# A change to a kernel

A Trainium2 kernel in raw Bass. Each change is traced through the code before it is run; then its result is given, and at the end why.

## The inputs

From the reference program:

~~~python
D_MODEL = 1024
BATCH = 1
SEQ = 512
DEPTH = 1
MLA_HEADS = 8
MLA_NOPE = 64
MLA_ROPE = 32
MLA_V = 64
MLA_QK = MLA_NOPE + MLA_ROPE
MLA_Q_RANK = 384
MLA_KV_RANK = 256
ROPE_THETA = 10000.0
NSA_HEADS = 8
NSA_KV_HEADS = 2
NSA_GROUP = NSA_HEADS // NSA_KV_HEADS
NSA_HEAD_DIM = 64
N_BRANCH = 3
CMP_BLOCK = 32
CMP_STRIDE = 16
CMP_HIDDEN = 128
SEL_BLOCK = 64
SEL_TOP_N = 16
WINDOW = 512
FORCE_SCORE = 1e4
REL_BUCKETS = 32
REL_MAX_DIST = 128
D_FF = 4 * D_MODEL
Q_BLOCK = 128
SEL_Q_BLOCK = 64
EPS = 1e-6
MLA_OUT = MLA_HEADS * MLA_V
NSA_OUT = NSA_HEADS * NSA_HEAD_DIM
MIX_WIDTH = MLA_OUT + NSA_OUT
IN_SPLIT_SIZES = (MLA_Q_RANK, MLA_KV_RANK, MLA_ROPE, NSA_HEADS * NSA_HEAD_DIM,
                  2 * N_BRANCH * NSA_KV_HEADS * NSA_HEAD_DIM, N_BRANCH * NSA_HEADS)
D_IN = sum(IN_SPLIT_SIZES)
kernel_name = "hymba_mla_nsa_hybrid_block"
_drawn_inputs = setup_inputs
def setup_inputs(seed: int = 0) -> dict:
    key = jax.random.key(seed)
    ks = jax.random.split(key, 21)
    L = DEPTH
    def nrm(k, shape, scale):
        return jax.random.normal(k, shape, jnp.float32) * scale
    def gain(k, shape):
        return 1.0 + 0.01 * jax.random.normal(k, shape, jnp.float32)
    return {
        "x": nrm(ks[0], (BATCH, SEQ, D_MODEL), 1.0),
        "ln1_g": gain(ks[1], (L, D_MODEL)),
        "w_in": nrm(ks[2], (L, D_MODEL, D_IN), D_MODEL ** -0.5),
        "mla_cq_norm_g": gain(ks[3], (L, MLA_Q_RANK)),
        "mla_ckv_norm_g": gain(ks[4], (L, MLA_KV_RANK)),
        "mla_w_uq": nrm(ks[5], (L, MLA_Q_RANK, MLA_HEADS * MLA_QK), MLA_Q_RANK ** -0.5),
        "mla_w_ukv": nrm(ks[6], (L, MLA_KV_RANK, MLA_HEADS * (MLA_NOPE + MLA_V)), MLA_KV_RANK ** -0.5),
        "mla_q_gain": gain(ks[7], (L, MLA_QK)),
        "mla_k_gain": gain(ks[8], (L, MLA_QK)),
        "nsa_q_gain": gain(ks[9], (L, NSA_HEAD_DIM)),
        "nsa_k_gain": gain(ks[10], (L, N_BRANCH, NSA_HEAD_DIM)),
        "nsa_cmp_pe": nrm(ks[11], (L, 2, CMP_BLOCK, NSA_HEAD_DIM), 0.1),
        "nsa_cmp_w1": nrm(ks[12], (L, 2, CMP_BLOCK * NSA_HEAD_DIM, CMP_HIDDEN), (CMP_BLOCK * NSA_HEAD_DIM) ** -0.5),
        "nsa_cmp_w2": nrm(ks[13], (L, 2, CMP_HIDDEN, NSA_HEAD_DIM), CMP_HIDDEN ** -0.5),
        "rel_bias": nrm(ks[14], (REL_BUCKETS, NSA_HEADS), 0.5),
        "grp_norm_mla": gain(ks[15], (L, MLA_OUT)),
        "grp_norm_nsa": gain(ks[16], (L, NSA_OUT)),
        "w_o": nrm(ks[17], (L, MIX_WIDTH, D_MODEL), MIX_WIDTH ** -0.5),
        "ln2_g": gain(ks[18], (L, D_MODEL)),
        "w_up": nrm(ks[19], (L, D_MODEL, D_FF), D_MODEL ** -0.5),
        "w_down": nrm(ks[20], (L, D_FF, D_MODEL), D_FF ** -0.5),
    }
def setup_inputs(seed=0):
    import zlib
    import numpy as np
    out = dict(_drawn_inputs(seed))
    spreads = {}
    factors = {'ln1_g': 4.749,
     'mla_cq_norm_g': 8.0,
     'mla_ckv_norm_g': 7.623,
     'mla_q_gain': 8.0,
     'mla_k_gain': 8.0,
     'nsa_q_gain': 8.0,
     'nsa_k_gain': 8.0,
     'grp_norm_mla': 8.0,
     'grp_norm_nsa': 8.0,
     'ln2_g': 7.643}
    for name, (base, spread) in spreads.items():
        noise = np.random.default_rng([zlib.crc32(name.encode()), seed]).standard_normal(out[name].shape)
        drawn = base * np.exp(spread * noise) if base else spread * noise
        out[name] = __import__('jax').numpy.asarray(drawn.astype(out[name].dtype))
    for name, factor in factors.items():
        out[name] = (out[name] * factor).astype(out[name].dtype)
    return out
~~~

## The kernel

This version passes the check below. Parts that the changes do not touch are left out, as marked.

~~~python
from contextlib import ExitStack
import concourse.bass as bass
import numpy as np
from concourse import mybir
F32 = mybir.dt.float32
F32R = mybir.dt.float32r
ALU = mybir.AluOpType
ACT = mybir.ActivationFunctionType
AX = mybir.AxisListType
P = 128
D_MODEL, SEQ, D_FF = 1024, 512, 4096
NT = SEQ // P
KD = D_MODEL // P
HEADS = 8
NOPE, ROPE, QK, VD = 64, 32, 96, 64
Q_RANK, KV_RANK = 384, 256
HD = 64
CMP_BLOCK, CMP_STRIDE, CMP_HIDDEN = 32, 16, 128
N_CMP = SEQ // CMP_STRIDE - 1
NC = 32
# ... lines 21 to 25 left out
IN_BLOCKS = {
    "cq": [(0, Q_RANK)],
    "ckv": [(Q_RANK, KV_RANK + ROPE)],
    "nq": [(Q_RANK + KV_RANK + ROPE, HEADS * HD)],
# ... lines 30 to 34 left out
RAW, RING = 3, 5
def weight_pieces():
    out = []
    def add(what, count, width, split=True, first=0):
        out.extend((what, i, width, split) for i in range(first, count))
    add("cq", 4, 2 * BLOCK_COLS["cq"])
    add("ckv", 4, 2 * BLOCK_COLS["ckv"])
    add("uq", Q_RANK // P, HEADS * QK)
    add("ukv", KV_RANK // P, HEADS * (NOPE + VD))
# ... lines 44 to 52 stand in the diff
            add(("down", half, c), UP_HALF // 2, 1024)
    return out
PIECES = weight_pieces()
# ... lines 56 to 60 left out
FAR_LEAST = CMP_STRIDE * (NC - 1) + CMP_BLOCK - 1
# ... lines 62 to 66 left out
    def mark(self, key=0):
        self.count += self.step
        self.known[self.name, key] = self.count
        return self.sem, self.step
    def at(self, key=0):
        return self.sem, self.known.get((self.name, key), self.step)
UNITS = [("mla", t, h) for t in range(NT) for h in range(HEADS)]
N_MLA = len(UNITS)
for _b, _t in (("sel", 3), ("win", 3), ("sel", 2), ("win", 2), ("cmp", 3), ("sel", 1), ("cmp", 2), ("win", 1), ("cmp", 1),
               ("sel", 0), ("win", 0), ("cmp", 0)):
    UNITS += [(_b, _t, h) for h in range(1 if _b == "cmp" else HEADS)]
OUTS = list(dict.fromkeys(u[0:2] for u in UNITS))
QK_ROWS = [(b, t) for b in ("uq", "ukv") for t in range(NT)]
TURN_AT = {2: QK_ROWS[-2], 5: QK_ROWS[-1]}
PARTS = [o for o in OUTS if o[0] in ("win", "cmp")]
# ... lines 82 to 84 left out
WO_AT = {}
for _n, _u in enumerate(WO_UNITS):
    WO_AT.setdefault(_u, []).append((*WO_JOBS[_n // 2], _n % 2))
# ... lines 88 to 94 stand in the diff
ROW_END = [unit_of(r, 3) for r in range(len(ROWS))]
PAIR_KEYS = {ROW_END[8 + t] + 1: t for t in range(NT)}
PAIR_QUERIES = {25: 3, N_MLA + 13: 2, N_MLA + 23: 1, N_MLA + 43: 0}
# ... lines 98 to 101 left out
DENSE += [("wo", *job) for job in WO_JOBS]
# ... lines 103 to 119 left out
for _m, _n in enumerate(SPLITS[RING:]):
# ... lines 121 to 124 left out
    if _what == "wo":
        SPLIT_AT_UNIT.setdefault(N_MLA + WO_SPLIT[PIECES[_n][1]], []).append(_n)
    elif _g == ("wo", 0, NT - 1, 1):
        SPLIT_AT_UNIT.setdefault(N_MLA + 58, []).append(_n)
    elif _g in (("nq", NT - 1), ("nkv", NT - 1)):
        SPLIT_AT_UNIT.setdefault(1 + unit_of(ROWS.index(_g), PIECES[SPLITS[_m]][1]), []).append(_n)
    elif _g in _early:
# ... lines 132 to 137 stand in the diff
for _name, _n in (("ident", P), ("mask", SEQ), ("rope", NT * 64), ("g_q", QK), ("g_k", QK), ("g_nq", HD), ("g_nk", 3 * HD),
                  ("pe", 2 * CMP_BLOCK // 2), ("w2", 2 * HD), ("rel", HEADS)):
    if _name == "rel":
# ... lines 141 to 144 left out
def build(nc, a, out, known):
    with ExitStack() as ctx:
        base = (nc.sbuf_base + 63) // 64 * 64
        top = [base]
        def place(name, cols, dt=F32, at=None, parts=P):
            off = top[0] if at is None else at
            if at is None:
                top[0] += cols * 4
            assert off + cols * 4 <= nc.sbuf_usable_end, (name, off)
            return nc.alloc_sbuf_tensor_at(name, [parts, cols], dt, offset=off)[:, :]
# ... lines 155 to 183 left out
        raw_row = raw_all.rearrange("p (b n) -> p b n", b=2)
# ... lines 185 to 187 left out
        o_nsa = place("o_nsa", 2 * 512).rearrange("p (b n) -> p b n", b=2)
# ... lines 189 to 195 left out
        o_mla = place("o_mla", NT * 512, at=r_mla).rearrange("p (t n) -> p t n", t=NT)
        gain_row = place("gain_row", D_MODEL, at=r_mla, parts=1)
        c_row = place("c_row", NT * (Q_RANK + KV_RANK), at=r_mla + 4096).rearrange("p (t n) -> p t n", t=NT)
        r_mk = r_mla + NT * HEADS * P * 4
        gain_c = place("gain_c", Q_RANK + KV_RANK, at=r_mk)
        onehot = place("onehot", VEC, at=r_mk + 2560, parts=33)
        bias_vec = place("bias_vec", VEC, at=r_mk + 2560 + VEC * 4, parts=8)
# ... lines 203 to 206 left out
        ln2_row = place("ln2_row", 2 * D_MODEL, at=r_mk).rearrange("p (b n) -> p b n", b=2)
        ln2_sq = place("ln2_sq", D_MODEL, at=r_mk + 8192)
        qk_row = place("qk_row", 2 * HEADS * QK, at=r_nsa).rearrange("p (b n) -> p b n", b=2)
        qk_out = place("qk_out", HEADS * QK, at=r_nsa + 6144)
        qk_sq = place("qk_sq", HEADS * QK, at=r_nsa + 9216)
        rope_t = place("rope_t", HEADS * ROPE, at=r_temp)
# ... lines 213 to 219 stand in the diff
        kc_sq = place("kc_sq", HD, at=r_mk + 16128, parts=64)
        r_mv = r_mk + 16384
        gain_grp = place("gain_grp", D_MODEL, at=r_mv)
# ... lines 223 to 228 stand in the diff
        a_hi = place("a_hi", UP_HALF * SEQ, F32R, at=r_mla).rearrange("p (f s) -> p f s", f=UP_HALF)
        a_lo = place("a_lo", UP_HALF * SEQ, F32R, at=r_mla + UP_HALF * SEQ * 4).rearrange("p (f s) -> p f s", f=UP_HALF)
        relu_b = place("relu_b", 2 * 512, at=r_work).rearrange("p (b n) -> p b n", b=2)
        sq_b = place("sq_b", 2 * 512, at=r_work + 4096).rearrange("p (b n) -> p b n", b=2)
        def const(name, parts=P):
            at, n = CONST_AT[name]
            return consts[0:parts, at:at + n]
        ident = const("ident")
        rope = const("rope").rearrange("p (t n) -> p t n", t=NT)
# ... lines 238 to 248 left out
        ss_mix, rs_mix = stat(2 * NT), stat(2 * NT)
        pe_col, kc_ss, kc_rs = stat(2), stat(1), stat(1)
        ones = stat(P)[0:1, :]
        banks = [psum(f"bank{i}") for i in range(8)]
        D, T, S, O = banks[0:2], banks[2:4], banks[4:6], banks[6:8]
        TD = T + D
# ... lines 255 to 263 left out
        dense_done, turned = signal("dense_done"), signal("turned")
# ... lines 265 to 267 left out
        probs, relu_done, a_hi_done = signal("probs"), signal("relu_done"), signal("a_hi_done")
        act_pt, exp_small = signal("act_pt"), signal("exp_small")
        summed, scaled, turn_lo = signal("summed"), signal("scaled"), signal("turn_lo")
        lows, dve_pt, o_used = signal("lows"), signal("dve_pt"), signal("o_used")
        mixed_last = signal("mixed_last")
        dve_step, x2_done, sq_done, a_lo_done = signal("dve_step"), signal("x2_done"), signal("sq_done"), signal("a_lo_done")
        y_done = signal("y_done")
        rsqrt_done, pool_step, roped = signal("rsqrt_done"), signal("pool_step"), signal("roped")
        o_summed, mix_done = signal("o_summed"), signal("mix_done")
        vec_dram = nc.dram_tensor("bias_by_distance", [HEADS, VEC], F32, kind="Internal").ap()
        def bank_of(kind, key):
            return known.get(("bank", kind, key), 0)
# ... lines 280 to 325 left out
        def _(pool):
# ... lines 327 to 341 left out
            pool.tensor_scalar(const("g_q"), const("g_q"), -float(QK) ** -0.5, 1.0, ALU.mult, ALU.mult).then_inc(*pool_step.mark("gq"))
            pool.tensor_scalar(const("g_nq"), const("g_nq"), -float(HD) ** -0.5, 1.0, ALU.mult, ALU.mult).then_inc(*pool_step.mark("gnq"))
            pool.wait_ge(*pool_step.at("gq"))
            for name, tab in (("g_q", tab_q), ("g_k", tab_k)):
# ... lines 346 to 353 left out
                ins.then_inc(*pool_step.mark(name))
# ... lines 355 to 360 left out
            ins.then_inc(*pool_step.mark("kr"))
            def head_rsqrt(name, t):
# ... lines 363 to 365 left out
                pool.tensor_tensor(rs, ss, half_neg, ALU.pow).then_inc(*rsqrt_done.mark((name, t)))
            def rotate(name, t):
# ... lines 368 to 370 left out
                tmp = rope_t.rearrange("p (h n) -> p h n", h=HEADS)
# ... lines 372 to 378 left out
                ins.then_inc(*pool_step.mark(("rot", name, t)))
                pool.wait_ge(*pool_step.at(("rot", name, t)))
                pool.wait_ge(*dve_step.at(("gain", name, t)))
                pool.tensor_tensor(fin[:, :, NOPE:QK], fin[:, :, NOPE:QK], tmp, ALU.add).then_inc(*roped.mark((name, t)))
# ... lines 383 to 393 left out
            for b in ("nq", "nkv"):
                for t in range(NT):
                    j = t % 2
                    n = 8 if b == "nq" else 4
# ... lines 398 to 403 stand in the diff
                               ).then_inc(*biasc_in.mark(h))
            pool.dma_start(gain_grp, a["gain_grp"]).then_inc(*gaing_in.mark())
            def mix_row_of(g, t):
                pool.wait_ge(*squares.at(("mix", g, t)))
                at = g * NT + t
                rsqrt(("mix", g, t), rs_mix[:, at:at + 1], ss_mix[:, at:at + 1], 512)
                i = MIXES.index((g, t))
                if (g, t) == (1, 0):
                    return
# ... lines 413 to 419 stand in the diff
            def sum_branches(kind, t):
# ... lines 421 to 436 stand in the diff
            for kind in ("win", "cmp"):
                sum_branches(kind, 1)
# ... lines 439 to 441 left out
            mix_row_of(1, 1)
            ln2_rsqrt(3)
            ln2_rsqrt(2)
            mix_row_of(1, 0)
# ... lines 446 to 448 left out
        def _(act):
            act.dma_start(ident, a["consts"][:, 0:P]).then_inc(*ident_in.mark())
            def split_hi(n):
                m, width = SPLIT_AT[n], PIECES[n][2]
                act.wait_ge(*raw_in[n % RAW].at(n))
                if m >= RING:
                    act.wait_ge(*used_by(SPLITS[m - RING]))
                act.activation(w_hi[:, m % RING, 0:width], raw[:, n % RAW, 0:width], ACT.Copy).then_inc(*hi_done.mark(n))
# ... lines 457 to 459 left out
            def to_hi(key, dst, cols, width):
                act.wait_ge(*turned.at(key))
                src = TD[bank_of("T", key)][:, 0:cols * width].rearrange("p (k s) -> p k s", k=cols)
                if key[0] == "mix":
                    src = backwards(src)
                act.activation(dst, src, ACT.Copy).then_inc(*turn_hi.mark(key))
# ... lines 466 to 517 left out
            def turned_out(name, t, half):
                key = (name, t, half)
                act.wait_ge(*turned.at(key))
                src = TD[bank_of("T", key)][0:QK, :].rearrange("p (h s) -> p h s", h=4)
                if name == "uq":
                    src = backwards(src)
                dst = m_q[0:QK, t, 4 * half:4 * half + 4, :] if name == "uq" else m_k[0:QK, 4 * half:4 * half + 4, t * P:(t + 1) * P]
                act.activation(dst, src, ACT.Copy).then_inc(*copied.mark(("turned", key)))
            for i, (name, t) in enumerate(QK_ROWS):
# ... lines 527 to 529 left out
                src = [D[bank_of("D", (name, t, c))][:, 0:4 * w].rearrange("p (h n) -> p h n", h=4) for c in range(2)]
# ... lines 531 to 571 left out
            def row_in(key):
# ... lines 573 to 587 left out
                if b == "nq":
                    act.activation(square, bank, ACT.Square).then_inc(*squares.mark(key))
                    act.activation(raw_row[:, j, :], bank, ACT.Copy).then_inc(*copied.mark(key))
                else:
                    src = bank.rearrange("p (b v n) -> p b v n", b=2, v=2)
                    two_b = lambda r: r[:, 0:256].rearrange("p (b n) -> p b n", b=2)
                    act.activation(two_b(square), src[:, :, 0, :], ACT.Square).then_inc(*squares.mark(key))
                    act.activation(n_v[:, t, :, :], src[:, :, 1, :], ACT.Copy).then_inc(*copied.mark(("nv", t)))
                    act.activation(two_b(raw_row[:, j, :]), src[:, :, 0, :], ACT.Copy).then_inc(*copied.mark(key))
# ... lines 597 to 601 left out
            def pair_his(n):
                if n in PAIR_KEYS:
# ... lines 604 to 606 left out
                    act.wait_ge(*dve_step.at(("turned", ("nkv", t))))
# ... lines 608 to 611 left out
                if n in PAIR_QUERIES:
                    t = PAIR_QUERIES[n]
                    dst = q_pairs[t % 2]
                    if n >= N_MLA:
                        act.wait_ge(*(mixed.at(N_MLA - 1) if t == 2 else scores.at(UNITS.index(("win", t + 2, HEADS - 1)))))
                    act.wait_ge(*dve_step.at(("turned", ("nq", t))))
# ... lines 618 to 620 left out
            for n in range(N_MLA):
# ... lines 622 to 628 left out
                if n - 1 in ROW_END:
                    row_in(ROWS[ROW_END.index(n - 1)])
                for m in SPLIT_AT_UNIT.get(n, ()):
                    split_hi(m)
            def top_taps(t):
                act.wait_ge(*turned.at(("taps", t)))
                bank = TD[bank_of("T", ("taps", t))][:, 0:2 * P].rearrange("p (j s) -> p j s", j=2)
                for i in range(2):
# ... lines 637 to 643 stand in the diff
                act.activation(square, src, ACT.Square, accum_out=ss_mix[:, g * NT + t:g * NT + t + 1]).then_inc(*squares.mark(("mix", g, t)))
            for n in range(N_MLA, N_MLA + 3):
                if (n - 3) % 2 == 0:
# ... lines 647 to 661 left out
            for n in range(N_MLA, last + 6):
# ... lines 663 to 671 left out
                if u in (6, 8, 10, 12):
                    act.wait_ge(*o_used.at(("mla", u // 2 - 3)))
# ... lines 674 to 682 left out
                if done >= N_MLA and (done < last) and UNITS[done][0] == "cmp" and UNITS[done][1] > 0:
                    t = UNITS[done][1]
                    act.wait_ge(*o_summed.at(("cmp", t)))
# ... lines 686 to 697 left out
            act.wait_ge(*o_used.at(("cmp", 0)))
# ... lines 699 to 720 left out
        def _(dve):
# ... lines 722 to 729 left out
            def to_lo(key, dst, hi, cols):
                dve.wait_ge(*turn_hi.at(key))
                src = TD[bank_of("T", key)][:, 0:cols * P].rearrange("p (k s) -> p k s", k=cols)
                if key[0] == "mix":
                    src = backwards(src)
# ... lines 735 to 763 left out
                dve.tensor_copy(bias_vec[:, lo:hi], TD[bank_of("T", ("vec", j))][0:8, 0:hi - lo]).then_inc(*dve_step.mark(f"vec{j}"))
# ... lines 765 to 808 left out
            def head_rows(name, t):
# ... lines 810 to 827 left out
                dve.tensor_tensor(fin, row, tab[:, t, 0:QK].unsqueeze(1).to_broadcast([P, HEADS, QK]),
                                  ALU.mult).then_inc(*dve_step.mark(("gain", name, t)))
# ... lines 830 to 840 left out
            def low_unit(n):
# ... lines 842 to 847 left out
                if kind == "cmp":
# ... lines 849 to 851 left out
                    dve.tensor_tensor(s.rearrange("p (g n) -> p g n", g=2), bank[:, 0:256].rearrange("p (g n) -> p g n", g=2),
                                      bias_c[:, t, :, :], ALU.add).then_inc(*dve_step.mark(("c0", t)))
                    dve.wait_ge(*dve_step.at(("c0", t)))
                    dve.tensor_reduce(nm, s3, AX.X, ALU.min).then_inc(*dve_step.mark(("c1", t)))
# ... lines 856 to 858 left out
                    dve.tensor_tensor(s3, s3, nm.unsqueeze(2).to_broadcast([P, HEADS, NC]), ALU.subtract).then_inc(*lows.mark(n))
# ... lines 860 to 864 left out
            def pt_out(n):
                kind, t, h = UNITS[n]
                nk = 2 * P if kind == "cmp" else (t + 1) * P
                dve.wait_ge(*turned.at(("p", n)))
                if n >= 2:
                    dve.wait_ge(*mixed.at(n - 2))
                dve.tensor_copy(pt_buf[:, n % 2, 0:nk], TD[bank_of("T", ("p", n))][:, 0:nk]).then_inc(*dve_pt.mark(n))
            def out_row(kind, t):
# ... lines 873 to 883 left out
                if kind != "mla":
                    j = ("cmp", "sel", "win").index(kind)
                    dve.tensor_tensor(r, r, gates[:, t, 8 * j:8 * j + 8], ALU.mult).then_inc(*dve_step.mark(("d3", kind, t)))
                    dve.wait_ge(*dve_step.at(("d3", kind, t)))
                rb = r.unsqueeze(2).to_broadcast([P, HEADS, HD])
                dve.wait_ge(*mixed.at(n))
# ... lines 890 to 898 stand in the diff
                    if i >= 2 and PARTS[i - 2][1]:
                        dve.wait_ge(*o_summed.at(PARTS[i - 2]))
                    elif i >= 2:
                        dve.wait_ge(*o_used.at(PARTS[i - 2]))
                    dve.tensor_tensor(tmp.rearrange("p (h n) -> p h n", h=HEADS), bank, rb, ALU.mult).then_inc(*dve_step.mark(("o", kind, t)))
# ... lines 904 to 910 stand in the diff
                dve.wait_ge(*squares.at(key))
                dve.tensor_reduce(ss_row[:, 8 * (t % 2):8 * (t % 2) + n], square[:, 0:n * HD].rearrange("p (h n) -> p h n", h=n),
                                  AX.X, ALU.add).then_inc(*summed.mark(key))
            def nsa_row(key):
# ... lines 915 to 918 left out
                row = raw_row[:, j, 0:n * HD].rearrange("p (h n) -> p h n", h=n)
                dve.wait_ge(*rsqrt_done.at(key))
                dve.wait_ge(*copied.at(key))
                dve.tensor_tensor(row, row, rs.unsqueeze(2).to_broadcast([P, n, HD]), ALU.mult).then_inc(*dve_step.mark(("nr", key)))
                dve.wait_ge(*dve_step.at(("nr", key)))
                before = (b, t - 2) if t >= 2 else ("nq", NT - 2 + t) if b == "nkv" else None
                if before:
                    dve.wait_ge(*turned.at(before))
                fin = o_nsa[:, j, :]
                if b == "nq":
                    gain = const("g_nq").unsqueeze(1).unsqueeze(1).to_broadcast([P, 2, 4, HD])
                    dve.tensor_tensor(fin.rearrange("p (r g n) -> p g r n", r=4, g=2), row.rearrange("p (g r) n -> p g r n", g=2),
                                      gain, ALU.mult).then_inc(*scaled.mark(key))
                else:
                    gain = const("g_nk")[:, HD:3 * HD].rearrange("p (b n) -> p b n", b=2).unsqueeze(2).to_broadcast([P, 2, 2, HD])
                    dve.tensor_tensor(fin[:, 0:256].rearrange("p (b g n) -> p b g n", b=2, g=2), row.rearrange("p (b g) n -> p b g n", b=2),
                                      gain, ALU.mult).then_inc(*scaled.mark(key))
            def nsa_turned(key):
                b, t = key
                k = 4 if b == "nq" else 2
                dve.wait_ge(*turned.at(key))
                dst = (n_q if b == "nq" else n_k)[:, :, t * P:(t + 1) * P]
                src = TD[bank_of("T", key)][:, 0:k * P].rearrange("p (k s) -> p k s", k=k)
                dve.tensor_copy(dst, backwards(src) if b == "nq" else src).then_inc(*dve_step.mark(("turned", key)))
            def gate_row(t):
                dve.wait_ge(*copied.at(("cmp", t)))
                g = gates[:, t, :]
                dve.tensor_scalar(g, g, 1.0, None, ALU.add).then_inc(*dve_step.mark(("g0", t)))
                dve.wait_ge(*dve_step.at(("g0", t)))
                dve.reciprocal(g, g).then_inc(*dve_step.mark(("g1", t)))
            def pair_los(n):
                if n - 1 in PAIR_KEYS:
# ... lines 951 to 953 left out
                    for g in range(2):
                        ps = slice(64 * g, 64 * g + 64)
# ... lines 956 to 967 left out
            dve.wait_ge(*pool_step.at("gnq"))
# ... lines 969 to 996 left out
            def low_taps(t):
                bank = TD[bank_of("T", ("taps", t))][:, 0:2 * P].rearrange("p (j s) -> p j s", j=2)
                lo = int(t == 0)
                for i in range(2):
                    dve.wait_ge(*copied.at(("taps", t, i)))
                    dve.tensor_copy(tap_planes[HD:P, 2 * i:2 * i + 2, t * P - 1 + lo:(t + 1) * P - 1],
                                    bank[HD * i:HD * i + HD, :, lo:]).then_inc(*dve_step.mark(("taps", t, i)))
            def mix_lows(g, t):
# ... lines 1005 to 1010 stand in the diff
                    dve.wait_ge(*turned.at("gt"))
                    dve.tensor_copy(gate_t.rearrange("p (t s) -> p t s", t=NT),
                                    backwards(TD[bank_of("T", "gt")][0:24, :].rearrange("p (t s) -> p t s", t=NT))).then_inc(*dve_step.mark("gt"))
# ... lines 1014 to 1023 stand in the diff
                    dve.tensor_copy(bias_c[:, :, g, :], TD[bank_of("T", ("bc", g))].rearrange("p (t n) -> p t n", t=NT)).then_inc(*dve_step.mark(("bc", g)))
                if u == 9:
                    dve.wait_ge(*turned.at(("bc", 1)))
                    dve.tensor_copy(tap_planes[:, 4:6, 0:CMP_BLOCK:2], const("pe").rearrange("p (kv l) -> p kv l", kv=2)).then_inc(*dve_step.mark("pe_rows"))
                if u in (14, 18):
                    kv = (u - 14) // 4
                    dve.wait_ge(*turned.at(("hid", kv)))
                    bank = TD[bank_of("T", ("hid", kv))]
                    dve.tensor_copy(pe_col[:, kv:kv + 1], bank[:, 2 * N_CMP:2 * N_CMP + 1]).then_inc(*dve_step.mark(("pe", kv)))
                    dve.wait_ge(*dve_step.at(("pe", kv)))
                    dve.tensor_scalar(z_buf[:, 0, kv, :], bank[:, 0:2 * N_CMP], pe_col[:, kv:kv + 1], None, ALU.add).then_inc(*dve_step.mark(("z", kv)))
                if u in (16, 21):
# ... lines 1036 to 1038 left out
                    dve.tensor_scalar(e, e, 1.0, None, ALU.add).then_inc(*dve_step.mark(("e1", kv)))
                    dve.wait_ge(*dve_step.at(("e1", kv)))
                    dve.reciprocal(z_buf[:, 2, kv, :], e).then_inc(*dve_step.mark(("e2", kv)))
                    dve.wait_ge(*dve_step.at(("e2", kv)))
# ... lines 1043 to 1077 stand in the diff
                    dve.wait_ge(*x2_done.at((0, t, c)))
                xs = x[:, t, 512 * c:512 * c + 512]
                dve.tensor_tensor(xs, D[bank_of("D", ("wo", g, t, c))], xs, ALU.add).then_inc(*x2_done.mark((g, t, c)))
            last = len(UNITS)
            dve.wait_ge(*bias_in.at())
            for n in range(N_MLA, last + 9):
# ... lines 1084 to 1090 left out
                if n - 1 >= N_MLA and n - 1 < last and UNITS[n - 1][0] == "cmp":
                    t, m = UNITS[n - 1][1], out_of(n - 1)
                    dve.wait_ge(*probs.at(n - 1))
                    dve.tensor_reduce(den[:, 8 * (m % 4):8 * (m % 4) + 8], p_buf[:, (n - 1) % 2, 0:256].rearrange("p (h c) -> p h c", h=HEADS),
                                      AX.X, ALU.add).then_inc(*dve_step.mark(("den", t)))
# ... lines 1096 to 1108 left out
                for t in (3, 2):
                    if n - N_MLA == LN2_AT[t][1]:
                        dve.wait_ge(*gain2_in.at())
                        ln2_rows(t)
                    if n - N_MLA == LN2_AT[t][2]:
# ... lines 1114 to 1120 stand in the diff
            ln_lows(1, "ln2")
            residual(1, 0, 0)
            after(("wo", 1, 0, 0))
            residual(1, 0, 1)
            ln2_rows(0)
            after(("wo", 1, 0, 1))
            ln_lows(0, "ln2")
            for half in range(2):
                for f in range(UP_HALF):
# ... lines 1130 to 1132 left out
                    dve.tensor_tensor(sq_b[:, f % 2, :], relu_b[:, f % 2, :], relu_b[:, f % 2, :], ALU.mult).then_inc(*sq_done.mark((half, f)))
# ... lines 1134 to 1136 left out
                for c in range(2):
                    for i in range(UP_HALF // 2):
                        after(("down", half, c, i))
                    for t in range(NT):
# ... lines 1141 to 1145 left out
                        dve.tensor_tensor(xs, down_banks(half, c)[t], xs, ALU.add).then_inc(*done)
        @block.tensor
        def _(pe):
            bank_users = {"D": [], "T": []}
            def take(kind, key, freed_by):
                users = bank_users[kind]
                if len(users) >= 2:
                    sig, k = users[-2]
                    pe.wait_ge(*sig.at(k))
                known["bank", kind, key] = len(users) % 2
                users.append((sig_key := freed_by))
                return (D if kind == "D" else T)[(len(users) - 1) % 2]
# ... lines 1158 to 1170 left out
            def turn(key, tiles, freed_by, kind="T", step=P):
                bank = take(kind, key, freed_by)
                if kind == "D":
                    known["bank", "T", key] = 2 + known["bank", "D", key]
                for i, tile in enumerate(tiles):
                    k, m = tile.shape
                    ins = pe.transpose(bank[0:m, i * step:i * step + k], tile, ident[0:k, 0:k])
                ins.then_inc(*turned.mark(key))
# ... lines 1179 to 1203 left out
            def expand(name, t, c):
                k0, kn, w = (0, 3, 4 * QK) if name == "uq" else (3, 2, 4 * (NOPE + VD))
# ... lines 1206 to 1239 left out
            def vec(j):
                lo, hi = 512 * j, min(512 * (j + 1), VEC)
                bank = take("T", ("vec", j), (dve_step, f"vec{j}"))
                pe.matmul(bank[0:8, 0:hi - lo], const("rel", 33), onehot[:, lo:hi], start=True, stop=True).then_inc(*turned.mark(("vec", j)))
            pe.wait_ge(*gain1_in.at())
            pe.wait_ge(*dve_step.at("ones"))
            for half in range(2):
                bank = take("D", ("gain", half), (scaled, ("ln1", NT - 1, half)))
                pe.matmul(bank, ones, gain_row[:, 512 * half:512 * half + 512], start=True, stop=True).then_inc(*turned.mark(("gain", half)))
# ... lines 1249 to 1271 left out
            for i in range(len(QK_ROWS)):
                for c in range(2):
                    expand(*QK_ROWS[i], c)
                if i < NT:
                    turn_latent("ckv", i)
                    if i == 0:
                        pe.wait_ge(*onehot_in.at("table"))
                    vec(i)
                if i >= 2:
                    turn_heads(*QK_ROWS[i - 2])
            def score_unit(n):
                kind, t, h = UNITS[n]
                nk = (t + 1) * P
# ... lines 1285 to 1290 stand in the diff
                    ins = pe.matmul(bank[:, 0:nk], m_q[0:QK, t, h, :], m_k[0:QK, h, 0:nk], start=True, stop=True)
                elif kind == "cmp":
                    by_row = bank[:, 0:2 * P].rearrange("p (g r c) -> p r g c", g=2, r=4)
                    for r in range(4):
                        ins = pe.matmul(by_row[:, r], n_q[:, r, t * P:(t + 1) * P], k_cmp, start=True, stop=True)
                else:
# ... lines 1297 to 1299 left out
                    at = 4 + 2 * int(kind == "win") + h // 4
# ... lines 1301 to 1308 left out
            def mix_unit(n):
# ... lines 1310 to 1313 left out
                if m >= 2 and (h == 0 or kind == "cmp"):
                    k2, t2 = OUTS[m - 2]
                    pe.wait_ge(*(o_used.at((k2, t2)) if k2 in ("mla", "sel") else dve_step.at(("o", k2, t2))))
# ... lines 1317 to 1346 left out
            def hidden(kv, quarter):
# ... lines 1348 to 1360 left out
                if quarter == 3:
                    ins.then_inc(*turned.mark(("hid", kv)))
            def turn_mix(g, t):
                pe.wait_ge(*(mixed_last.at() if (g, t) == (1, 0) else mix_done.at((g, t))))
                turn(("mix", g, t), [mix_row[:, MIXES.index((g, t)) % 2, k * P:(k + 1) * P] for k in range(4)],
                     (turn_lo, ("mix", g, t)), kind="D")
            def compress(u):
# ... lines 1368 to 1371 left out
                if u == 3:
                    pe.wait_ge(*dve_step.at(("g1", NT - 1)))
                    turn("gt", [gates[:, t, :] for t in range(NT)], (dve_step, "gt"), kind="D")
                if u == 5:
                    pe.wait_ge(*dve_step.at("gt"))
                    turn("gates", [gate_t[:, t * P:(t + 1) * P] for t in range(NT)], (dve_step, "gates"), kind="D", step=24)
                if u in (7, 8):
                    g = u - 7
                    pe.wait_ge(*biasc_in.at(HEADS - 1))
                    turn(("bc", g), [bias_ct[:, g, t * P:(t + 1) * P] for t in reversed(range(NT))], (dve_step, ("bc", g)), kind="D")
                if u == 10:
# ... lines 1383 to 1403 stand in the diff
                    take("D", key, (x2_done, (g, t, c)))
                    pe.wait_ge(*turn_lo.at(("mix", g, t)))
                dst = D[known["bank", "D", key]]
                i = 4 * g + 2 * c + j
                h, l = piece("wo", i)
# ... lines 1409 to 1414 left out
                elif t == WO_LAST[g]:
                    used(ins, "wo", i)
# ... lines 1417 to 1426 left out
            pe.wait_ge(*dve_step.at(("turned", ROWS[7])))
            for n in range(N_MLA, last + 10):
                if n < last:
                    if UNITS[n] == ("cmp", NT - 1, 0):
                        pe.wait_ge(*dve_step.at("k_cmp"))
# ... lines 1432 to 1457 left out
            for f in range(STARTED):
                up(0, f, slice(0, P)).then_inc(*dense_done.mark(("up", 0, f)))
# ... lines 1460 to 1505 left out
    return np.eye(P, dtype=np.float32), mask, rope.reshape(P, -1), onehot
def kernel(**inputs):
# ... lines 1508 to 1532 left out
    ident, mask, rope, onehot = shape_constants()
    pe = v["nsa_cmp_pe"][0].reshape(2, CMP_BLOCK // 2, P).transpose(2, 0, 1).reshape(P, -1)
    w2 = v["nsa_cmp_w2"][0].transpose(1, 0, 2).reshape(P, -1)
# ... lines 1536 to 1547 left out
        ins = {k: nc.dram_tensor(k, x.shape, mybir.dt.from_np(x.dtype), kind="ExternalInput").ap() for k, x in arrays.items()}
# ... lines 1549 to 1552 left out
~~~

## The check

Each version is built for the chip and then run in the instruction-level simulator with its race detector on. The run must end, and the outputs must be finite and agree with the reference within bounds. A version can fail by a data race, a semaphore race, a deadlock, NaN or inf, wrong values, a read of memory that it has not written, or a refusal by the build. The simulator fills memory that was never written with NaN and refuses most reads of bytes that still belong to an earlier tile.

## Change 1, to the kernel above

~~~diff
--- before.py
+++ after.py
@@ -44,9 +44,9 @@
     add("nq", 4, 2 * BLOCK_COLS["nq"])
     add("nkv", 4, 2 * BLOCK_COLS["nkv"])
     add("cmp", 4, 2 * BLOCK_COLS["cmp"])
-    add("wo", RING, 1024)
+    add("wo", 1, 1024)
     add("w1", 4, 1024, False)
-    add("wo", 8, 1024, first=RING)
+    add("wo", 8, 1024, first=1)
     for half in range(2):
         add(("up", half), UP_HALF, 1024)
         for c in range(2):
@@ -88,7 +88,7 @@
 LN2_AT = {3: (56, 60, 62), 2: (62, 68, 69)}
 STARTED = 3
 WO_LAST = {0: NT - 1, 1: 0}
-WO_SPLIT = {0: 4, 1: 6, 2: 7, 3: 9, 4: 9, 5: 44, 6: 45, 7: 46}
+WO_SPLIT = {0: 2, 1: 15, 2: 17, 3: 18, 4: 20, 5: 44, 6: 45, 7: 46}
 ROWS = [(b, t) for b in ("nq", "nkv", "cmp") for t in range(NT)]
 def unit_of(row, piece_):
     return 2 * (4 * row + piece_) // 3
@@ -132,6 +132,9 @@
         SPLIT_AFTER.setdefault(DENSE[DENSE.index(_g) - 1], []).append(_n)
     else:
         SPLIT_AFTER.setdefault(_g, []).append(_n)
+KC_AT, VC_AT, KT_AT = 19, 23, 27
+TAIL = 3 * P
+TAIL_READ = {KC_AT: "kc0", VC_AT: ("vd", 3), KT_AT: "k_cmp"}
 def out_of(n):
     return OUTS.index(UNITS[n][0:2])
 CONST_AT, _at = {}, 0
@@ -213,7 +216,7 @@
         tap_planes = place("tap_planes", 6 * SEQ, at=r_mk).rearrange("p (j s) -> p j s", j=6)
         bias_ct = tap_planes[:, 4:6, :]
         v_diag = place("v_diag", 2 * 256, at=r_mk + 12288).rearrange("p (g n) -> p g n", g=2)
-        hid_v = place("hid_v", 2 * P, at=r_mk + 14336).rearrange("p (g h c) -> p g h c", g=2, h=4)
+        hid_v = place("hid_v", 2 * NC, at=r_mk + 14336).rearrange("p (g c) -> p g c", g=2)
         k_cmp = place("k_cmp", 2 * NC, at=r_mk + 15360)
         hid_k = place("hid_k", 2 * NC, at=r_mk + 15616)
         kc_row = place("kc_row", HD, at=r_mk + 15872, parts=64)
@@ -223,6 +226,8 @@
         gain_ln2 = place("gain_ln2", D_MODEL, at=r_nk)
         q_pairs = [place(f"q_pairs{i}", HEADS * P, F32R, at=r).rearrange("p (h s) -> p h s", h=HEADS)
                    for i, r in enumerate((r_mv + 4096, r_mla + 8192))]
+        o_third = place("o_third", 512, at=r_mk)
+        o_home = {3: o_nsa[:, 1, :], 2: o_nsa[:, 0, :], 1: o_third, 0: o_nsa[:, 1, :]}
         mix_row = place("mix_row", 2 * 512, at=r_mla + 12288).rearrange("p (b n) -> p b n", b=2)
         gate_t = place("gate_t", SEQ, at=r_bias_c, parts=24)
         z_buf = place("z_buf", 3 * 2 * 2 * N_CMP, at=r_mask).rearrange("p (a b n) -> p a b n", a=3, b=2)
@@ -398,6 +403,10 @@
                     pool.wait_ge(*summed.at((b, t)))
                     rsqrt((b, t), rs_row[:, 8 * j:8 * j + n], ss_row[:, 8 * j:8 * j + n], HD)
             pool.wait_ge(*mixed.at(N_MLA - 1))
+            pool.memset(v_diag, 0.0)
+            pool.memset(hid_v, 0.0)
+            pool.memset(hid_k, 0.0)
+            pool.memset(k_cmp, 0.0).then_inc(*pool_step.mark("zeros"))
             for h in range(HEADS):
                 pool.dma_start(bias_ct[32 * (h % 4):32 * (h % 4) + 32, h // 4, :],
                                bass.AP(vec_dram.tensor, h * VEC + NEAR, [[CMP_STRIDE, NC], [1, SEQ]])
@@ -413,7 +422,7 @@
                 if i >= 2:
                     pool.wait_ge(*turned.at(("mix", *MIXES[i - 2])))
                 pool.wait_ge(*rsqrt_done.at(("mix", g, t)))
-                src = o_mla[:, t, :] if g == 0 else o_nsa[:, t % 2, :]
+                src = o_mla[:, t, :] if g == 0 else o_home[t]
                 pool.tensor_scalar(mix_row[:, i % 2, :], src, rs_mix[:, at:at + 1], 1.0, ALU.mult, ALU.mult).then_inc(*pool_step.mark(("scaled", g, t)))
                 pool.wait_ge(*pool_step.at(("scaled", g, t)))
                 pool.tensor_tensor(mix_row[:, i % 2, :], mix_row[:, i % 2, :], gain_grp[:, 512 * g:512 * g + 512], ALU.mult).then_inc(*mix_done.mark((g, t)))
@@ -421,16 +430,17 @@
                 if kind == "cmp":
                     pool.wait_ge(*o_summed.at(("win", t)))
                 pool.wait_ge(*dve_step.at(("o", kind, t)))
-                pool.tensor_tensor(o_nsa[:, t % 2, :], o_nsa[:, t % 2, :], raw_row[:, PARTS.index((kind, t)) % 2, :], ALU.add).then_inc(*o_summed.mark((kind, t)))
+                pool.tensor_tensor(o_home[t], o_home[t], raw_row[:, PARTS.index((kind, t)) % 2, :], ALU.add).then_inc(*o_summed.mark((kind, t)))
             pool.wait_ge(*pair_lo.at(("k", NT - 1)))
             pool.dma_start(gain_ln2, a["gain_ln2"]).then_inc(*gain2_in.mark())
             pool.wait_ge(*gaing_in.at())
-            for t in range(NT):
+            for t in range(3):
                 mix_row_of(0, t)
-            sum_branches("win", 3)
             pool.wait_ge(*dve_step.at("kc_ss"))
             rsqrt("kc", kc_rs[0:64, :], kc_ss[0:64, :], HD)
-            sum_branches("win", 2)
+            mix_row_of(0, 3)
+            for t in (3, 2):
+                sum_branches("win", t)
             for t in (3, 2):
                 sum_branches("cmp", t)
                 mix_row_of(1, t)
@@ -637,7 +647,7 @@
                     act.activation(tap_planes[0:HD, 2 * i:2 * i + 2, t * P:(t + 1) * P], bank[HD * i:HD * i + HD, :, :],
                                    ACT.Copy).then_inc(*copied.mark(("taps", t, i)))
             def mix_square(g, t):
-                src = o_mla[:, t, :] if g == 0 else o_nsa[:, t % 2, :]
+                src = o_mla[:, t, :] if g == 0 else o_home[t]
                 i = MIXES.index((g, t))
                 if i:
                     act.wait_ge(*squares.at(("mix", *MIXES[i - 1])))
@@ -890,9 +900,9 @@
                 if kind == "mla":
                     dve.tensor_tensor(o_mla[:, t, :].rearrange("p (h n) -> p h n", h=HEADS), bank, rb, ALU.mult).then_inc(*o_used.mark((kind, t)))
                 elif kind == "sel":
-                    if t < 2:
-                        dve.wait_ge(*mix_done.at((1, t + 2)))
-                    dve.tensor_tensor(o_nsa[:, t % 2, :].rearrange("p (h n) -> p h n", h=HEADS), bank, rb, ALU.mult).then_inc(*o_used.mark((kind, t)))
+                    if t == 0:
+                        dve.wait_ge(*mix_done.at((1, NT - 1)))
+                    dve.tensor_tensor(o_home[t].rearrange("p (h n) -> p h n", h=HEADS), bank, rb, ALU.mult).then_inc(*o_used.mark((kind, t)))
                 else:
                     i = PARTS.index((kind, t))
                     tmp = raw_row[:, i % 2, :]
@@ -904,7 +914,7 @@
                     if t == 0:
                         dve.wait_ge(*dve_step.at(("o", kind, t)))
                         dve.wait_ge(*o_used.at(("sel" if kind == "win" else "win", t)))
-                        dve.tensor_tensor(o_nsa[:, t % 2, :], o_nsa[:, t % 2, :], tmp, ALU.add).then_inc(*o_used.mark((kind, t)))
+                        dve.tensor_tensor(o_home[t], o_home[t], tmp, ALU.add).then_inc(*o_used.mark((kind, t)))
             def nsa_sum(key):
                 b, t = key
                 n = 8 if b == "nq" else 4
@@ -1005,6 +1015,26 @@
                 at = (slice(None), slice(4 * g, 4 * g + 4), slice(t * P, (t + 1) * P))
                 to_lo(("mix", g, t), act_lo[at], act_hi[at], 4)
             def compress(u):
+                if u == KC_AT:
+                    dve.wait_ge(*turned.at("kc"))
+                    dve.tensor_copy(kc_row, S[1][0:64, TAIL:TAIL + HD]).then_inc(*dve_step.mark("kc0"))
+                    dve.wait_ge(*dve_step.at("kc0"))
+                    dve.tensor_tensor(kc_sq, kc_row, kc_row, ALU.mult).then_inc(*dve_step.mark("kc1"))
+                    dve.wait_ge(*dve_step.at("kc1"))
+                    dve.tensor_reduce(kc_ss[0:64, :], kc_sq, AX.X, ALU.add).then_inc(*dve_step.mark("kc_ss"))
+                if u == VC_AT:
+                    dve.wait_ge(*turned.at("vc"))
+                    for h in range(4):
+                        ps = slice(32 * h, 32 * h + 32)
+                        dve.tensor_copy(v_diag[ps, :, HD * h:HD * h + HD],
+                                        S[1][0:NC, TAIL:TAIL + 2 * HD].rearrange("p (g n) -> p g n", g=2)).then_inc(*dve_step.mark(("vd", h)))
+                if u == KT_AT - 1:
+                    dve.wait_ge(*rsqrt_done.at("kc"))
+                    dve.scalar_tensor_tensor(kc_sq, kc_row, kc_rs[0:64, :], const("g_nk", 64)[:, 0:HD], ALU.mult, ALU.mult).then_inc(*dve_step.mark("kc2"))
+                if u == KT_AT:
+                    dve.wait_ge(*turned.at("kcT"))
+                    dve.tensor_copy(k_cmp[0:64, 0:NC], S[1][0:64, TAIL:TAIL + NC]).then_inc(*dve_step.mark("k0"))
+                    dve.tensor_copy(k_cmp[64:128, NC:2 * NC], S[1][0:64, TAIL + NC:TAIL + 2 * NC]).then_inc(*dve_step.mark("k_cmp"))
                 if u in (1, 3, 5, 7):
                     low_taps(u // 2)
                 if u == 4:
@@ -1014,10 +1044,6 @@
                 if u == 6:
                     dve.wait_ge(*turned.at("gates"))
                     dve.tensor_copy(gates, TD[bank_of("T", "gates")][:, 0:NT * 24].rearrange("p (t n) -> p t n", t=NT)).then_inc(*dve_step.mark("gates"))
-                    dve.memset(v_diag, 0.0).then_inc(*dve_step.mark("vd0"))
-                    dve.memset(hid_v, 0.0).then_inc(*dve_step.mark("hv0"))
-                    dve.memset(hid_k, 0.0).then_inc(*dve_step.mark("hk0"))
-                    dve.memset(k_cmp, 0.0).then_inc(*dve_step.mark("kd0"))
                 if u in (8, 9):
                     g = u - 8
                     dve.wait_ge(*turned.at(("bc", g)))
@@ -1043,35 +1069,12 @@
                     z = z_buf[:, 0, kv, :].rearrange("p (g c) -> p g c", g=2)
                     r = z_buf[:, 2, kv, :].rearrange("p (g c) -> p g c", g=2)
                     if kv == 0:
+                        dve.wait_ge(*pool_step.at("zeros"))
                         dve.tensor_tensor(hid_k.rearrange("p (g c) -> p g c", g=2)[:, :, 0:N_CMP], z, r, ALU.mult).then_inc(*dve_step.mark("hid_k"))
                     else:
-                        for g in range(2):
-                            rep = lambda v: v[:, g, :].unsqueeze(1).to_broadcast([P, 4, N_CMP])
-                            dve.tensor_tensor(hid_v[:, g, :, 0:N_CMP], rep(z), rep(r), ALU.mult).then_inc(*dve_step.mark(("hid_v", g)))
+                        dve.tensor_tensor(hid_v[:, :, 0:N_CMP], z, r, ALU.mult).then_inc(*dve_step.mark("hid_v"))
                 if u in (21, 23, 25, 27):
                     mix_lows(0, (u - 21) // 2)
-                if u == 22:
-                    dve.wait_ge(*turned.at("kc"))
-                    bank = TD[bank_of("T", "kc")]
-                    dve.tensor_copy(kc_row, bank[0:64, 0:HD]).then_inc(*dve_step.mark("kc0"))
-                    dve.wait_ge(*dve_step.at("kc0"))
-                    dve.tensor_tensor(kc_sq, kc_row, kc_row, ALU.mult).then_inc(*dve_step.mark("kc1"))
-                    dve.wait_ge(*dve_step.at("kc1"))
-                    dve.tensor_reduce(kc_ss[0:64, :], kc_sq, AX.X, ALU.add).then_inc(*dve_step.mark("kc_ss"))
-                if u == 24:
-                    dve.wait_ge(*turned.at("vc"))
-                    bank = TD[bank_of("T", "vc")]
-                    for h in range(4):
-                        ps = slice(32 * h, 32 * h + 32)
-                        dve.tensor_copy(v_diag[ps, :, HD * h:HD * h + HD], bank[ps, 0:2 * HD].rearrange("p (g n) -> p g n", g=2)).then_inc(*dve_step.mark(("vd", h)))
-                if u == 26:
-                    dve.wait_ge(*rsqrt_done.at("kc"))
-                    dve.scalar_tensor_tensor(kc_sq, kc_row, kc_rs[0:64, :], const("g_nk", 64)[:, 0:HD], ALU.mult, ALU.mult).then_inc(*dve_step.mark("kc2"))
-                if u == 28:
-                    dve.wait_ge(*turned.at("kcT"))
-                    bank = TD[bank_of("T", "kcT")]
-                    dve.tensor_copy(k_cmp[0:64, 0:NC], bank[0:64, 0:NC]).then_inc(*dve_step.mark("k0"))
-                    dve.tensor_copy(k_cmp[64:128, NC:2 * NC], bank[0:64, NC:2 * NC]).then_inc(*dve_step.mark("k_cmp"))
             def residual(g, t, c):
                 dve.wait_ge(*dense_done.at(("wo", g, t, c)))
                 if g:
@@ -1114,7 +1117,7 @@
                         ln_lows(t, "ln2")
             dve.wait_ge(*rsqrt_done.at(("mix", 1, 0)))
             dve.wait_ge(*turned.at(("mix", 1, 2)))
-            dve.scalar_tensor_tensor(mix_row[:, 1, :], o_nsa[:, 0, :], rs_mix[:, NT:NT + 1], gain_grp[:, 512:1024],
+            dve.scalar_tensor_tensor(mix_row[:, 1, :], o_home[0], rs_mix[:, NT:NT + 1], gain_grp[:, 512:1024],
                                      ALU.mult, ALU.mult).then_inc(*mixed_last.mark())
             ln2_rows(1)
             mix_lows(1, 0)
@@ -1285,6 +1288,8 @@
                 bank = S[n % 2]
                 if n >= 2:
                     pe.wait_ge(*(dve_step.at(("c0", UNITS[n - 2][1])) if UNITS[n - 2][0] == "cmp" else lows.at(n - 2)))
+                if n - 2 - N_MLA in TAIL_READ:
+                    pe.wait_ge(*dve_step.at(TAIL_READ[n - 2 - N_MLA]))
                 if kind == "mla":
                     if h % 4 == 0:
                         pe.wait_ge(*copied.at(("turned", ("ukv", t, h // 4))))
@@ -1383,21 +1388,19 @@
                     pe.wait_ge(*dve_step.at("pe_rows"))
                 if 10 <= u < 18:
                     hidden((u - 10) // 4, (u - 10) % 4)
-                if u == 21:
+                if u == KC_AT:
                     pe.wait_ge(*dve_step.at("hid_k"))
-                    bank = take("T", "kc", (dve_step, "kc0"))
-                    pe.matmul(bank[0:64, 0:HD], hid_k, const("w2")[:, 0:HD], start=True, stop=True).then_inc(*turned.mark("kc"))
-                if u == 23:
-                    pe.wait_ge(*dve_step.at(("hid_v", 1)))
-                    bank = take("T", "vc", (dve_step, ("vd", 3)))
+                    pe.matmul(S[1][0:64, TAIL:TAIL + HD], hid_k, const("w2")[:, 0:HD], start=True, stop=True).then_inc(*turned.mark("kc"))
+                if u == VC_AT:
+                    pe.wait_ge(*dve_step.at("hid_v"))
                     for g in range(2):
-                        ins = pe.matmul(bank[:, g * HD:(g + 1) * HD], hid_v[:, g, :, :].rearrange("p h c -> p (h c)"), const("w2")[:, HD:], start=True, stop=True)
+                        ins = pe.matmul(S[1][0:NC, TAIL + g * HD:TAIL + (g + 1) * HD], hid_v[:, g, :], const("w2")[:, HD:], start=True, stop=True)
                     ins.then_inc(*turned.mark("vc"))
                 if u in (19, 21, 23, 25):
                     turn_mix(0, (u - 19) // 2)
-                if u == 27:
+                if u == KT_AT:
                     pe.wait_ge(*dve_step.at("kc2"))
-                    turn("kcT", [kc_sq], (dve_step, "k_cmp"))
+                    pe.transpose(S[1][0:64, TAIL:TAIL + 64], kc_sq, ident[0:64, 0:64]).then_inc(*turned.mark("kcT"))
             def project_out(g, t, c, j):
                 key = ("wo", g, t, c)
                 if j == 0:
~~~

### Trace

1. The hunks, in order.
- `weight_pieces`: one `wo` piece, not `RING` = 5, precedes the four unsplit `w1` pieces; raw slots `n % RAW` shift.
- `WO_SPLIT`: pieces 0 to 4 split at NSA units 2, 15, 17, 18, 20.
- New `KC_AT, VC_AT, KT_AT = 19, 23, 27`, `TAIL` = 384, `TAIL_READ`.
- `hid_v` shrinks to [P, 2, 32].
- New `o_third` at `r_mk`; `o_home` maps tile 1 to it, tiles 0 and 3 to `o_nsa[:, 1]`, tile 2 to `o_nsa[:, 0]`.
- Pool: four memsets, the last marking `"zeros"`; `o_home` sources; the `kc` rsqrt moves ahead of `mix_row_of(0, 3)` and both `win` sums.
- ACT `mix_square`, DVE `out_row`: `o_home`; the `mix_done` wait stays only for t = 0.
- DVE `compress`: `kc`, `vc`, `kcT` are read from `S[1]` columns 384 on; memsets removed; one wait on `"zeros"`; `hid_v` in one instruction.
- PE: `score_unit` waits on `TAIL_READ`; `kc`, `vc`, `kcT` write `S[1]` without `take`.

2. Units. `N_MLA` = 32. With u = n − 32: sel 3 is 0–7, win 3 is 8–15, sel 2 is 16–23, win 2 is 24–31, cmp 3 is 32, sel 1 is 33–40. u = 19, 23, 27 give n = 51, 55, 59, all odd, so each scores into `S[1]`. All have t = 2, `nk` = 384, so the scores fill columns 0–383 and the tail 384–511 is free. The 128 columns of `vc` end exactly at 512. The bytes are disjoint, the bank is shared.

3. Does the tail matmul collide with the reader of the score? The Trainium skill, "PSUM — Partial Sum Buffer", states that two engines on one bank and 32-partition quadrant collide even at disjoint columns. PE's loop starts its body with `if n < last:` and the score side; the `compress` call lies in the lines left out (1432 to 1457). The new wait `n - 2 - N_MLA in TAIL_READ` holds `score_unit(53)` until `kc0`, which places the `kc` matmul before score 53. Before that matmul PE waits only `dve_step.at("hid_k")`, marked at DVE u = 16. `score_unit(51)` waited `lows.at(49)`. If `compress(19)` stands in trip n = 51, nothing printed makes the matmul wait for `lows.at(51)`. DVE's `low_unit(51)` reads `S[1]` once `scores` 51 is marked, and the matmul behind the score then writes partitions 0–63 of that bank. No printed line closes this. It closes if the matmul is issued ahead of the mark of score 51 or after a wait on `lows` 51, and those lines are left out. The same holds for `vc` at 55 and `kcT` at 59. On the DVE side, the tail reads wait on `turned`, and the next score waits on `kc0`, `("vd", 3)` or `k_cmp`; that direction is closed.

4. Written-bits. Every tail matmul has `start=True`, which clears bits, not data. It would damage a score only if it fell inside an accumulation group; PE issues `score_unit` and `compress` whole, so it cannot. The two `vc` matmuls each overwrite their own 64 columns.

5. The pool memsets among themselves. They write `v_diag` (`r_mk`+12288 to 14336), `hid_v` (14336 to 14592), `k_cmp` (15360 to 15616) and `hid_k` (15616 to 15872), all disjoint. They follow `pool.wait_ge(*mixed.at(N_MLA - 1))`, so the MLA keys under `r_mk` are no longer read. Only the fourth carries `"zeros"`. The Trainium skill, "GPSIMD Engine Reference", gives GPSIMD dispatch as the same instruction to all eight cores, each on its own 16 partitions, and completion as writes landed on all cores; it warns only of reads across cores. All four cover 128 partitions, so each core handles them in turn. That the fourth's completion covers the write drain of the first three is not stated there. DVE waits on `"zeros"` at u = 16 before `hid_k`, and its writes of `hid_v` (21), `v_diag` (23) and `k_cmp` (27) come later in its queue. A small doubt remains on the three unmarked memsets.

6. Values and operands. `hid_v[:, g, :]` is [128, 32] with column 31 zero; the product with `w2[:, HD:]` gives [32, 64] per g. The old form repeated `hid_v` four times along M so that each quadrant held the same rows; now DVE copies partitions 0–31 to 32h, single-input copies from PSUM with quadrant-aligned starts. The result in `v_diag` is the same. The `kcT` transpose yields [64, 64] at 384–447, read as two halves of `NC` = 32. Pool touches no PSUM.

7. `o_third` covers `r_mk` bytes 0–2047, which is `tap_planes` plane 0. Its writer, `out_row("sel", 1)`, comes after unit 40 and waits `mixed.at(n)` for that unit; the `hidden` matmuls at u 10–13 precede it on PE, and DVE waited `turned.at(("hid", kv))` at u = 14 and 18. Closed. `ln2_row` also sits at `r_mk`, [P, 2, 1024]: slot 0 is bytes 0–4095, slot 1 is 4096–8191. `ln2_rows(3)` runs at u = 60, `ln2_rows(2)` at 68. If the slot is `t % 2`, tile 3 misses `o_third` and tile 2 overwrites it. On pool, `mix_row_of(1, 1)` precedes `ln2_rsqrt(3)` and `ln2_rsqrt(2)`, and it waits on its own `("scaled", 1, 1)`, the last read of `o_third`. A DVE wait on the ln2 rsqrt would therefore close it for either slot; the body of `ln2_rows` is left out.

8. The removed wait for sel 1, `mix_done.at((1, 3))`, now guards sel 0, which takes `o_nsa[:, 1]` after tile 3. Tile 2 has `o_nsa[:, 0]` alone in this phase. The last mix reads `o_home[0]`, matching its writer. This holds.

9. Pool reorder and deadlock. `kc_ss` is marked at DVE u = 19 and needs only PE's `kc`. `rsqrt_done("kc")` is needed at u = 26. `mix_row_of(0, 3)` waits for `turned` of `MIXES[i - 2]`, turned at PE u = 21, and PE needs its `mix_done` at u = 25. `sum_branches("win", 3)` now runs later, but `raw_row` slot 0 is rewritten only by cmp 3 after u = 32. No cycle appears. With three `take("T")` calls gone, bank parity is recomputed by `take` itself.

10. Weight stream. Order is now wo0, w1 ×4, wo1…: wo0 splits at u = 2 and frees its raw slot; wo1–wo4 split at 15, 17, 18, 20, and `hidden` uses the w1 pieces at u 10–17. Split order stays ascending (2, 15, 17, 18, 20, 44), so ring waits keep their order. The loader and its slot-release waits are left out.

11. Weighing. Steps 4 and 6 to 10 show no fault on printed lines. Step 3 shows a TensorE write into `S[1]` whose only printed waits, `hid_k` and `lows` 49, do not order it against DVE's read of score 51 in the same bank and quadrants. Step 5 adds a weaker doubt of the same kind. Both would appear as a data race, first at u = 19 or, for the memsets, at u = 16. The forecast is a PSUM bank conflict on `S[1]`, with a pass possible if the omitted loop order places the tail matmul safely.

Verdict before the run: it fails with a data race (chance of passing: 42 in 100).

### Result

The version failed with a data race.

~~~text
PsumBankConflict: PSUM bank conflict (core 0): DVE READ(bank5) and the earlier PE WRITE(bank5) both use PSUM bank 5, partitions 0-31, and nothing orders them: the earlier instruction is PE instruction #1162 and engine DVE is only synchronized with PE instructions through #1161.
Prior Instruction I-5063 :  PE Matmult wait:S[dve_step]>=74 out=[dt.float32@bank5_set+384:[[512, 64], [1, 64]]] in=[dt.float32@consts_69_set+1376:[[1512, 128], [1, 64]], dt.float32@hid_k_95_set:[[64, 128], [1, 64]]] start_tensor_calc=True stop_tensor_calc=True tile_size=(128, 64) tile_position=(0, 0)  update:S[turned]++1
Current Instruction I-2565 : DVE TENSOR_TENSOR_REDUCE_ADD_MIN wait:S[probs]>=50 out=[dt.float32@s_buf_63_set+512:[[1024, 128], [1, 384]], dt.float32@stats_72_set+63:[[384, 128], [1, 1]]] in=[dt.float32@bank5_set:[[512, 128], [1, 384]], dt.float32@bias_61_set+1664:[[4096, 128], [1, 384]], 100000000000000000000000000000, 1] isa_opcode=174 verify=True op_name=TENSOR_TENSOR_REDUCE_ADD_MIN rd1_en=True subdim=0 shape=CustomDveShape.TTSS imm2=0.0 row=1 perf_max=0 stateful=False 
~~~

## Trying a fix

Step 3 found it: #1161 is score 51, #1162 the `kc` matmul at `bank5_set+384`, and the DVE reduction into `s_buf` reads `bank5_set`. PE must wait for `lows` of unit `N_MLA + u` before each tail write, so one guard covers `kc`, `vc` and `kcT`.

~~~diff
--- before.py
+++ after.py
@@ -1389,4 +1389,6 @@
                 if 10 <= u < 18:
                     hidden((u - 10) // 4, (u - 10) % 4)
+                if u in TAIL_READ:
+                    pe.wait_ge(*lows.at(N_MLA + u))
                 if u == KC_AT:
                     pe.wait_ge(*dve_step.at("hid_k"))
~~~

The wait puts each tail write after DVE's read of the score in `S[1]`; `TAIL_READ` already guards the next score. The new risk is a deadlock. The message shows the DVE read synchronized only through #1161, so at u = 19 it needs nothing behind the new wait, and 55 and 59 likely follow the same loop order. The unmarked memsets, the `ln2_row` overlap and the left-out weight loader could still hide a second fault, but passing is more likely. Chance of passing: 82 in 100.

The patched version passed the check.

The pass confirms that the wait on `lows` orders the tail write behind DVE's read; the patched version was not run on a chip. It cures the fault. It gives up the overlap of that read with the tail write and with PE's later work. The forecast's view of 55 and 59 rested on left-out lines, as did the place where `lows` is marked for a `sel` or `win` unit, and the guards at 55 and 59 were not tested alone. The tail write could perhaps stand in `score_unit` instead, after its waits and before the score matmul; that rests on left-out lines for the order of DVE's tail read behind the score.

## Why change 1 failed

The rule is in the message and in the Trainium skill, "PSUM — Partial Sum Buffer": two engines on one bank and quadrant collide even at disjoint columns. The earlier kernel put `kc` in a bank from `take("T", "kc", ...)`, apart from the scores, and its reuse waited for `kc0`.

On a chip (not run), an overlap would end with status 1004 and could corrupt the scores read.

The trace in hindsight. Step 3 decided it. It rested on the left-out position of `compress` in PE's loop; the message shows the matmul after the last PE instruction that DVE had waited for.

Step 9 is false in "slot 0 is rewritten only by cmp 3": `PARTS` indices 0, 2, 4, 6 are win 3, cmp 3, win 1, win 0, so three later parts rewrite it.

The patched version keeps the three unmarked memsets of step 5 and the `o_third` overlap of step 7, so the checker accepts both; that settles nothing for the chip. Steps 7, 9 and 10 rested on left-out lines (`ln2_rows`, `MIXES`, the loader).

To carry over. When a change packs a small matmul output into spare columns of a PSUM bank that another engine reads, check that the write is issued before the mark that the reader waits on, or after a wait on the read. Disjoint columns in the same bank and quadrant order nothing.
